# Adaptive-norm transformer block with attention, routed experts, gated mixers and feed-forward

A Trainium2 kernel in Tile, and a series of changes to it. Each change is traced through the code, then its result is given.

The kernel takes 256 tokens of 1024 features through an attention block, eight groups of routed experts, a second gated mixer and a feed-forward, with the residual stream held on chip. `Stream` brings weights in as 8 KiB-per-partition tiles on the sync queue in the order in which they were added, each into a named slot with one buffer, and hands them out. In the expert loop every group `g` uses eight gate-and-up weights for `pgu` and four down weights for `pd`, and `scatter` adds the result to `pacc`, which was seeded with the residual. A conditional block, `beyond`, handles experts that have more than 32 tokens. The framework derives all semaphores from the tile accesses, and a tile gets its slot only once the previous holder's accesses are over.

## The inputs

The reference program's inputs, by name, type and shape:

~~~text
x: float32 [1, 256, 1024]
c: float32 [1, 1024]
norm_mix_g: float32 [1, 1024]
norm_ffn_g: float32 [1, 1024]
norm_final_g: float32 [1024]
w_ada: float32 [1, 1024, 6144]
b_ada: float32 [1, 6144]
w_in: float32 [1, 1024, 2056]
b_fgate: float32 [1, 8]
w_pool: float32 [1, 4, 128, 128]
pool_scale: float32 [1, 512]
w_out: float32 [1, 1024, 1024]
w_router_group: float32 [1, 1024, 4]
b_router_group: float32 [1, 4]
w_router_expert: float32 [1, 4, 1024, 8]
b_router_expert: float32 [1, 4, 8]
w_expert_gate: float32 [1, 4, 8, 1024, 256]
w_expert_up: float32 [1, 4, 8, 1024, 256]
w_expert_down: float32 [1, 4, 8, 256, 1024]
norm1_g_2: float32 [1, 1024]
w_in_2: float32 [1, 1024, 5632]
b_gate_2: float32 [1, 2048]
lb_logits_2: float32 [2, 512]
hg_norm_g_2: float32 [1, 512]
w_o_sb_2: float32 [1, 512, 1024]
w_o_hg_2: float32 [1, 512, 1024]
w_out_2: float32 [1, 1024, 1024]
norm2_g_2: float32 [1, 1024]
w_ff1_2: float32 [1, 1024, 4096]
w_ff2_2: float32 [1, 4096, 1024]
final_g_2: float32 [1024]
~~~

## The kernel

This version passes the check below. Parts that the changes do not touch are left out, as marked.

~~~python
from contextlib import ExitStack
from itertools import chain
import numpy as np
import concourse.bass as bass
import concourse.tile as tile
from concourse import mybir
from concourse.bass import ds
F32 = mybir.dt.float32
F32R = mybir.dt.float32r
BF = mybir.dt.bfloat16
I32 = mybir.dt.int32
AF = mybir.ActivationFunctionType
OP = mybir.AluOpType
AX = mybir.AxisListType
PSUM = bass.MemoryType.PSUM
EPS = 1e-6
C_IO, C_TG, C_TE, C_SEL, C_PRC, C_N = 0, 32, 36, 44, 52, 116
V_C, V_GM, V_GF, V_G1, V_G2, V_BG, V_PS, V_HG, V_LB, V_BF, V_BR, V_BA, V_N = 0, 8, 16, 24, 32, 40, 56, 60, 64, 72, 73, 109, 157
def nb(tag):
    return {"f3": 3, "t5": 5}.get(tag, 4)
class Stream:
    def __init__(self, nc, look):
        self.nc, self.look = nc, look
        self.srcs, self.raw, self.n_load = [], {}, 0
        self.whole, self.halves, self.parts, self.slots = [], [], [], {}
        self.split_pool, self.pool_lo, self.held, self.late = None, False, 0, None
# ... lines 27 to 33 left out
    def load_to(self, n):
        while self.n_load < min(n, len(self.srcs)):
            src, slot = self.srcs[self.n_load]
            pool, tag = self.slots[slot]
            t = pool.tile([128, 2048], F32, name=f"w{slot}", tag=tag)
            self.nc.sync.dma_start(t, src)
            self.raw[self.n_load] = t
            self.n_load += 1
    def next(self):
        i = self.whole.pop(0)
        self.load_to(i + 1)
        return self.raw.pop(i)
    def split_to(self, n):
        nc = self.nc
        while len(self.parts) + self.held < n and self.halves:
            i, h = self.halves.pop(0)
            self.load_to(i + 1)
            w = self.raw[i][:, 1024 * h:1024 * h + 1024]
            if h:
                del self.raw[i]
            hi = self.split_pool.tile([128, 1024], F32R, name="whi")
            lo = self.split_pool.tile([128, 1024], F32R, name="wlo")
            nc.scalar.activation(hi, w, AF.Copy)
            low = lambda e, lo=lo, w=w, hi=hi: e.tensor_tensor(lo, w, hi.bitcast(F32), op=OP.subtract)
            if self.late is not None:
# ... lines 59 to 62 left out
    def flush(self):
        for f in self.late:
            f(self.nc.vector)
        self.late = None
    def unsplit(self):
        i = self.halves.pop(0)[0]
        self.halves.pop(0)
        self.load_to(i + 1)
        return self.raw.pop(i)
    def next2(self, ahead=True):
        self.split_to(1 + self.held)
        t = self.parts.pop(0)
        if ahead:
            self.split_to(self.look)
        return t
# ... lines 78 to 85 left out
def tile_kernel(tc, a, out):
    nc = tc.nc
    ctx = ExitStack()
    with ctx:
        ctx.enter_context(tc.manual_schedule())
        body(tc, nc, ctx, a, out)
LOOK, LOOK3 = 2, 3
SOME = (1, 1, 1, 1, 1, 3, 2, 2)
ND = 256
def body(tc, nc, ctx, a, out):
    ring = ctx.enter_context(tc.tile_pool(name="ring", bufs=1))
    hp_ = ctx.enter_context(tc.tile_pool(name="hp", bufs=1))
    cp = ctx.enter_context(tc.tile_pool(name="cp", bufs=1))
    def pad(pool, n):
        pool.tile([128, n // 4], F32, name="pad", bufs=1)
    pad(hp_, 288)
    V, S, G = nc.vector, nc.scalar, nc.gpsimd
    mm = nc.tensor.matmul
# ... lines 104 to 110 left out
    def sub(t, *ix):
        return tuple(x[ix] for x in t)
    xt = cp.tile([128, 2, 1024], F32, name="xt")
    nc.sync.dma_start(xt, a["x"])
    vec = cp.tile([128, V_N], F32, name="vec")
    nc.sync.dma_start(vec, a["vec"])
    cst = cp.tile([128, C_N], F32, name="cst")
    nc.sync.dma_start(cst, a["cst"])
    jp = cp.tile([128, 128], I32, name="jp")
    G.iota(jp, pattern=[[1, 128]], base=0, channel_multiplier=-1)
    ident = cp.tile([128, 128], F32, name="ident")
    V.tensor_scalar(ident, jp, 0, None, op0=OP.is_equal)
    lt = cp.tile([128, 128], F32, name="lt")
    V.tensor_scalar(lt, jp, 0, None, op0=OP.is_gt)
# ... lines 125 to 127 left out
    ring2 = p1.enter_context(tc.tile_pool(name="ring2", bufs=1))
    p1a = ExitStack()
    ctx.callback(p1a.close)
    wp = p1a.enter_context(tc.tile_pool(name="wp", bufs=LOOK + 1))
    q1 = p1a.enter_context(tc.tile_pool(name="q1", bufs=1))
    ps = p1a.enter_context(tc.tile_pool(name="ps", bufs=1, space=PSUM))
    pad(wp, 32)
    wf = q1.tile([128, 8, 8], F32, name="wf")
    nc.sync.dma_start(wf, a["w_f"])
    wpl = q1.tile([128, 4, 128], F32, name="wpl")
    wr = cp.tile([128, 8, 36], F32, name="wr")
    st = Stream(nc, LOOK)
    st.split_pool = wp
    st.slots.update({i: (ring if i < 4 else ring2, f"w{i}") for i in range(11)})
    st.slots.update({15: (hp_, "hT"), 16: (hp_, "hL")})
    plan = "a0-7 0-7 i0-4 0-4 b0-3 5-8 i5 9 b4 10 b5 5 i6 6 b6-7 7-8 c0 0 i7 1 c1-2 2-3 o0 8 c3 10 c4 5 c5 7 o1 0 c6 4 c7 2 o2 3 o3 10"
    src = {"a": (a["w_ada"][0], 0), "b": (a["w_ada"][1], 0), "c": (a["w_ada"][2], 0), "i": (a["w_in"], 1), "o": (a["w_out"], 1)}
    def span(x):
        lo, _, hi = x.partition("-")
        return range(int(lo), int(hi or lo) + 1)
# ... lines 148 to 152 left out
    ones = cp.tile([128, 1], F32, name="ones")
    V.memset(ones, 1.0)
    identb = q1.tile([128, 128], BF, name="identb")
    V.tensor_copy(identb, ident)
    cmb = q1.tile([128, 128], BF, name="cmb")
    V.tensor_scalar(cmb, lt, -1e30, None, op0=OP.mult)
    selb = q1.tile([128, 8], BF, name="selb")
    V.tensor_copy(selb, cst[:, C_SEL:C_SEL + 8])
    ltb = cp.tile([128, 128], BF, name="ltb")
    V.tensor_copy(ltb, lt)
    ones32 = q1.tile([128, 32], F32, name="ones32")
    V.memset(ones32, 1.0)
    onesb = cp.tile([128, 128], BF, name="onesb")
    V.memset(onesb, 1.0)
    cT = vec[:, V_C:V_C + 8]
    ce = q1.tile([128, 8], F32, name="ce")
# ... lines 169 to 171 left out
    cs = q1.tile([128, 8, 32], F32, name="cs")
# ... lines 173 to 175 left out
    lb = cp.tile([128, 4], F32, name="lb")
    olb = cp.tile([128, 4], F32, name="olb")
    le_ = q1.tile([128, 2, 4], F32, name="le_")
    V.tensor_tensor(lb, lbl[:, 0], lbl[:, 1], op=OP.max)
    V.tensor_tensor(le_, lbl, lb[:, None, :].to_broadcast([128, 2, 4]), op=OP.subtract)
    S.activation(le_, le_, AF.Exp)
    V.tensor_tensor(lb, le_[:, 0], le_[:, 1], op=OP.add)
# ... lines 183 to 185 left out
    def nat():
        S.preload_act_table_set("natural_log_exp_and_others")
    def inv_sqrt(dst, v, pool, n):
        w = pool.tile([128, n], F32, name="isw", bufs=2)
        u = pool.tile([128, n], F32, name="isu", bufs=2)
# ... lines 191 to 193 left out
        V.tensor_tensor(u, u, w, op=OP.mult)
        V.scalar_tensor_tensor(dst, u, 1.5, w, op0=OP.add, op1=OP.mult)
    def rms_scale(dst, src, pool, sq):
        ss = pool.tile([128, 2], F32, name="ss")
        for t in range(2):
            S.activation(sq[:, t], src[:, t], AF.Square, scale=1.0 / 32.0, accum_out=ss[:, t:t + 1])
        V.tensor_scalar(ss, ss, EPS, None, op0=OP.add)
        inv_sqrt(dst, ss, pool, 2)
    def scale_rows(dst, src, r, t):
        if t == 0:
            V.tensor_scalar(dst[:, t], src[:, t], r[:, t:t + 1], None, op0=OP.mult)
        else:
            S.activation(dst[:, t], src[:, t], AF.Copy, scale=r[:, t:t + 1])
    xn = cp.tile([128, 2, 1024], F32, name="xn")
    r1 = q1.tile([128, 2], F32, name="r1")
    rms_scale(r1, xt, q1, xn)
    for t in range(2):
        scale_rows(xn, xt, r1, t)
    def transposed(ps, tag, src):
        r = []
        for c2 in range(4):
            pt = ps.tile([128, 2, 256], F32, name="ptr", tag=tag, bufs=nb(tag))
# ... lines 216 to 222 left out
    modT = cp.tile([128, 6, 8], F32, name="modT")
    def ada_first():
        last = None
        for d in range(9):
            if d < 8:
                w = st.next()
                pa = ps.tile([128, 512], F32, name="pa", tag="m", bufs=2)
# ... lines 230 to 232 left out
                mr = q1.tile([128, 256], F32, name="mr", bufs=2)
# ... lines 234 to 241 left out
    def ada_next(g):
        j4 = lambda x: x.rearrange("p (j c) -> p j c", j=4)
        acc = j4(xn.rearrange("p t d -> p (t d)"))
        p = ps.tile([128, 512], F32, name="pa", tag="m", bufs=2)
# ... lines 246 to 256 left out
        mr = q1.tile([128, 512], F32, name="mr2")
        S.activation(mr, p, AF.Copy)
        yield
        p = ps.tile([128, 4, 128], F32, name="pa", tag="m", bufs=2)
# ... lines 261 to 265 left out
    def mod(m):
        return modT[:, m]
    wfh = q1.tile([128, 8, 8], F32R, name="wfh")
    wfl = q1.tile([128, 8, 8], F32R, name="wfl")
    V.tensor_copy(wfh, wf)
    V.tensor_tensor(wfl, wf, wfh.bitcast(F32), op=OP.subtract)
    def evac_split(pool, src, hi, lo, scale=1.0, bias=None, v=0):
        t = pool.tile([128, 256], F32, name="evt", bufs=3)
# ... lines 274 to 287 left out
    A1 = q1.tile([128, 8], F32, name="A1")
    hT = hp_.tile([128, 8, 256], F32R, name="hT", tag="hT")
    hL = hp_.tile([128, 8, 256], F32R, name="hL", tag="hL")
# ... lines 291 to 297 left out
    kT = q1.tile([128, 4, 256], F32, name="kT", tag="kT")
    vt = q1.tile([128, 2, 512], F32, name="vt")
    F3 = q1.tile([128, 256], BF, name="F3")
    G.memset(F3, 0.0)
    catH = q1.tile([128, 8, 256], F32R, name="catH")
    catL = q1.tile([128, 8, 256], F32R, name="catL")
    pf = ps.tile([128, 256], F32, name="pf", tag="a", bufs=4)
    for k in range(8):
        mmx(pf[0:8], (wfh[:, k], wfl[:, k]), (hT[:, k], hL[:, k]), start=(k == 0), stop=(k == 7))
    fz = q1.tile([8, 256], F32, name="fz", tag="mr", bufs=2)
    S.activation(fz, pf[0:8], AF.Identity, bias=vec[0:8, V_BF:V_BF + 1])
    fa = q1.tile([8, 256], F32, name="fa", tag="mr", bufs=2)
# ... lines 310 to 313 left out
    fF = q1.tile([8, 256], F32, name="fF")
# ... lines 315 to 319 left out
    def feat(w, dst, scale=1.0):
        p = ps.tile([128, 256], F32, name="pp", tag="a", bufs=4)
        for k in range(8):
            mmx(p, sub(w, slice(None), slice(128 * k, 128 * k + 128)), (hT[:, k], hL[:, k]), start=(k == 0), stop=(k == 7))
        S.activation(dst, p, AF.Copy, scale=scale)
    adas = chain(ada_next(1), ada_next(2))
    def some(n):
        for _ in range(n):
            next(adas, None)
# ... lines 329 to 331 left out
    for i in range(2):
        pv = [ps.tile([128, 256], F32, name="pv", tag="a", bufs=4) for t in range(2)]
# ... lines 334 to 343 left out
    def pooled(g):
        s = up[g]
        for i in range(g + 1):
            n = 1 << i
            s_ = q1.tile([128, 272], F32, name="s1") if i % 2 else scr2[:, 768:1040]
# ... lines 349 to 351 left out
        df = q1.tile([128, 16], F32, name="df")
# ... lines 353 to 355 left out
    def pool_end(g):
        V.scalar_tensor_tensor(up[g][:, 32:], sums.pop(g)[:, 32:], 1.0 / (2 << g), up[g][:, 32:], op0=OP.mult, op1=OP.subtract)
    def pool_out(g):
        p = ps.tile([128, 256], F32, name="ppo", tag="a", bufs=4)
        mm(p, wpl[:, g], up.pop(g)[:, 16:], start=True, stop=True)
        i = (6, 4, 3, 2)[g]
        evac_split(q1, p, catH[:, i], catL[:, i], vec[:, V_PS + g:V_PS + g + 1])
    scr = q1.tile([128, 2048], F32, name="scr", tag="scr")
    scr2 = q1.tile([128, 1040], F32, name="scr2", tag="scr2")
# ... lines 365 to 367 left out
    SL = (slice(256, 384), slice(0, 256))
    sc, mxs, prob, PT = {}, {}, {}, {}
    def scores(hp):
        pair = (2 * hp, 2 * hp + 1)
        for h in pair:
            sc[h] = ps.tile([128, 384], F32, name="s", tag="s", bufs=2)
# ... lines 374 to 378 left out
        for h in pair:
            for t in range(2):
                mm(sc[h][:, SL[t]], selb[0:96, h:h + 1].to_broadcast([96, 128]), F3[0:96, 0:128 * (t + 1)], start=False, stop=False)
        for h in pair:
            for t in range(2):
                mm(sc[h][:, 256 - 128 * t:384 - 128 * t], identb, cmb, start=False, stop=(t == 1))
        for h in pair:
            s_ = sc[h]
            mx = q1.tile([128, 4], F32, name="mx", bufs=4)
# ... lines 388 to 396 left out
    def normed(hp):
        for h in (2 * hp, 2 * hp + 1):
            mx, p_ = mxs.pop(h), prob[h]
            V.reciprocal(mx[:, 2:4], mx[:, 2:4])
            for t in range(2):
                V.tensor_scalar(p_[:, SL[t]], p_[:, SL[t]], mx[:, 2 + t:3 + t], None, op0=OP.mult)
    def turned(hp):
        for h in (2 * hp, 2 * hp + 1):
            p_ = prob.pop(h)
            pt = ps.tile([128, 384], F32, name="pT", tag="a", bufs=4)
            nc.tensor.transpose(pt[:, 0:128], p_[:, 256:384], ident)
            nc.tensor.transpose(pt[:, 128:256], p_[:, 0:128], ident)
            nc.tensor.transpose(pt[:, 256:384], p_[:, 128:256], ident)
            PT[h] = PTs[h % 2]
            if h % 2:
                V.tensor_copy(PT[h], pt)
            else:
                S.activation(PT[h], pt, AF.Copy)
    def values(hp):
        po = ps.tile([128, 256], F32, name="po", tag="a", bufs=4)
        for t in range(2):
            for j in range(2):
                h = 2 * hp + j
                mm(po[64 * j:64 * j + 64, 128 * t:], vt[:, t, 64 * h:64 * h + 64], PT[h][:, 256 * t:256 + 128 * t],
                   start=(t == 0), stop=(t == 1))
        i = (0, 1, 5, 7)[hp]
        evac_split(q1, po, catH[:, i], catL[:, i])
    for i in range(4):
# ... lines 425 to 434 left out
        up[3 - i] = q1.tile([128, 272], F32, name="up", bufs=2)
# ... lines 436 to 443 left out
    def rows_of(ps, tag, m, dst):
        pgs = []
        for h in range(2):
            p = ps.tile([128, 4, 128], F32, name="pgb", tag=tag, bufs=4)
            for c in range(4):
                nc.tensor.transpose(p[:, c], mod(m)[:, 4 * h + c:4 * h + c + 1].to_broadcast([128, 128]), ident)
            pgs.append(p)
        yield
        for h, p in enumerate(pgs):
            S.activation(dst[:, 512 * h:512 * h + 512], p.rearrange("p c d -> p (c d)"), AF.Copy)
        yield
    ss2 = cp.tile([128, 2, 2], F32, name="ss2")
    def residual(acc, gain, dst, h, t, pool, ss):
        c = slice(512 * h, 512 * h + 512)
        m = pool.tile([128, 512], F32, name="rm", tag=("vt", "kT")[t])
        if gain is not None:
            V.tensor_tensor(m, acc, gain[:, c], op=OP.mult)
            V.tensor_tensor(dst[:, t, c], dst[:, t, c], m, op=OP.add)
        else:
            V.tensor_tensor(dst[:, t, c], acc, dst[:, t, c], op=OP.add)
        return lambda: S.activation(m, dst[:, t, c], AF.Square, scale=1.0 / 32.0, accum_out=ss[:, t, h:h + 1])
    def row_product(ps, tag, actT, n_k, st, hook=None, last=0):
        acc = [ps.tile([128, 512], F32, name="acc", tag=tag, bufs=nb(tag)) for _ in range(2)]
        n_u = n_k // 2
        def part(u, w, t):
            for k in (2 * u, 2 * u + 1):
                mmx(acc[t], sub(actT, slice(None), k, slice(128 * t, 128 * t + 128)),
                    sub(w, slice(None), slice(512 * (k % 2), 512 * (k % 2) + 512)), start=(k == 0), stop=(k == n_k - 1))
# ... lines 472 to 486 left out
    def row_norm(ss, pool, r, n=2):
        ms = pool.tile([128, n], F32, name="ms", bufs=2)
        V.scalar_tensor_tensor(ms, ss[:, :, 0], EPS, ss[:, :, 1], op0=OP.add, op1=OP.add)
        inv_sqrt(r, ms, pool, n)
        return r
    A2 = cp.tile([128, 8], F32, name="A2")
    SH2 = mod(3)
    def token_block(pool, ps, tag, h2T, t):
        for b in range(2):
            pt = ps.tile([128, 4, 128], F32, name="pn", tag=tag, bufs=4)
            for c in range(4):
                d = 4 * b + c
                nc.tensor.transpose(pt[:, c], xn[:, t, 128 * d:128 * d + 128], ident)
            for c in range(4):
                d = 4 * b + c
                o = h2T[:, d, 128 * t:128 * t + 128]
                if b:
                    S.activation(o, pt[:, c], AF.Identity, scale=A2[:, d:d + 1], bias=SH2[:, d:d + 1])
                else:
                    V.tensor_scalar(o, pt[:, c], A2[:, d:d + 1], SH2[:, d:d + 1], op0=OP.mult, op1=OP.add)
    xT = []
    def turned1(t, h):
        pt = ps.tile([128, 4, 128], F32, name="pn", tag="a", bufs=4)
        for c in range(4):
            d = 4 * h + c
            nc.tensor.transpose(pt[:, c], xt[:, t, 128 * d:128 * d + 128], ident)
        o = xT[0][:, 4 * h:4 * h + 4, 128 * t:128 * t + 128]
        if t:
            S.activation(o, pt, AF.Copy)
        else:
            V.tensor_copy(o, pt)
    gbf = cp.tile([128, 1024], F32, name="gbf", tag="gbf")
    br = q1.tile([128, 36], F32, name="br")
    pb = ps.tile([128, 36], F32, name="pb", tag="s", bufs=2)
    pl = ps.tile([128, 2, 36], F32, name="pl", tag="s", bufs=2)
    def logits(t, ks):
        for k in ks:
            mm(pl[:, t], xT[0][:, k, 128 * t:128 * t + 128], wr[:, k], start=(k == 0), stop=(k == 7))
    units = iter(range(4))
    gb = []
    def between():
# ... lines 528 to 531 left out
        elif n == 1:
            pool_out(0)
            values(3)
            gb.append(q1.tile([128, 1040], F32, name="gb", tag="scr2")[:, 0:1024])
            list(rows_of(ps, "a", 2, gb[0]))
        some(1)
    acc = row_product(ps, "a", (catH, catL), 8, st, between)
    for t in range(2):
        residual(acc[t], gb[0], xt, 0, t, q1, ss2)()
    step = []
    def after(acc=None):
        n = len(step)
        step.append(n)
        if n == 0:
            V.scalar_tensor_tensor(A2, mod(4), 1.0, vec[:, V_GF:V_GF + 8], op0=OP.add, op1=OP.mult)
            for k in range(8):
                mm(pb, SH2[:, k:k + 1].to_broadcast([128, 128]), wr[:, k], start=(k == 0), stop=(k == 7))
            V.tensor_tensor(br, pb, vec[:, V_BR:V_BR + 36], op=OP.add)
            V.tensor_tensor(wr, wr, A2[:, :, None].to_broadcast([128, 8, 36]), op=OP.mult)
        elif n == 1:
            xT.append(q1.tile([128, 2048], F32, name="x1T", tag="scr").rearrange("p (d t) -> p d t", d=8))
            turned1(0, 0)
            turned1(1, 0)
        elif n == 3:
            residual(acc[0], gb[0], xt, 1, 0, q1, ss2)()
        elif n == 4:
            turned1(0, 1)
            logits(0, range(8))
    acc = row_product(ps, "a", (catH, catL), 8, st, after, 2)
    residual(acc[1], gb[0], xt, 1, 1, q1, ss2)()
    logits(1, range(4))
    gate5 = rows_of(ps, "a", 5, gbf)
    next(gate5)
    turned1(1, 1)
    logits(1, range(4, 8))
    r2 = row_norm(ss2, q1, cp.tile([128, 2], F32, name="r2"))
    next(gate5)
    L = cp.tile([128, 2, 36], F32, name="L")
    for t in range(2):
        V.scalar_tensor_tensor(L[:, t], pl[:, t], r2[:, t:t + 1], br, op0=OP.mult, op1=OP.add)
    for t in range(2):
        S.activation(xn[:, t], xt[:, t], AF.Copy, scale=r2[:, t:t + 1])
    p1a.close()
    p2 = ExitStack()
    ctx.callback(p2.close)
    pr = ExitStack()
    ctx.callback(pr.close)
    ring3 = pr.enter_context(tc.tile_pool(name="ring3", bufs=1, side="right", reuse_waits="tile"))
    extra = (11, 12, 13, 14, 17)
    st.slots.update({i: (ring3, f"w{i}") for i in extra})
    n_pre = len(st.srcs)
    slots = [9, 15, 16, 5, 7, 2, 1, 0, 3, 6, 4, 8, 10]
    n_s, n_x = len(slots), len(extra)
    n = 0
    for g in range(8):
        for i in range(12):
            slot = extra[n - n_s] if n_s <= n < n_s + n_x else slots[(n if n < n_s else n - n_s - n_x) % n_s]
            st.add(a["w_gu"][g, i] if i < 8 else a["w_dn"][g, i - 8], False, slot)
            n += 1
    n = 0
    for name in ("w_in2", "w_o", "w_out2", "w_ff"):
        for i in range(a[name].shape[0]):
            st.add(a[name][i], True, (2, 1, 0, 3)[n % 4])
            n += 1
    q2 = p2.enter_context(tc.tile_pool(name="q2", bufs=1, reuse_waits="tile"))
    def rt(shape, name, dt=F32):
        return q2.tile([128] + shape, dt, name=name)
    def bc(x, n):
        return x[:, :, None].to_broadcast([128, 2, n])
    def first_best(src, shape, weights, name):
        n = shape[-1]
# ... lines 603 to 607 left out
        yield o, m
        V.tensor_tensor(o, src, m[..., None].to_broadcast(full), op=OP.is_equal)
        yield
        for w in (weights[:, None, :], weights[:, None, None, :]):
            if len(w.shape) == len(full):
                V.tensor_tensor(o, o, w.to_broadcast(full), op=OP.mult)
        yield
        V.tensor_reduce(b, o, axis=AX.X, op=OP.max)
        yield
        V.tensor_tensor(o, o, b[..., None].to_broadcast(full), op=OP.is_equal)
    lg = L[:, :, 0:4]
    LE = L[:, :, 4:36].rearrange("p t (g e) -> p t g e", g=4)
# ... lines 620 to 634 left out
    S.activation(ed, ed, AF.Exp)
    og8 = og[:, :, :, None].to_broadcast([128, 2, 4, 8])
    wt = rt([2, 2, 4], "wt")
    def weights():
# ... lines 639 to 649 left out
    pm = p2.enter_context(tc.tile_pool(name="pm", bufs=1, space=PSUM, reuse_waits="tile"))
    pacc = [[pm.tile([128, 512], F32, name="y", tag="y", bufs=4) for h in range(2)] for t in range(2)]
    for t in range(2):
        for h in range(2):
            mm(pacc[t][h], ident, xt[:, t, 512 * h:512 * h + 512], start=True, stop=False)
    sv = selb2.rearrange("p t g e -> p t (g e)")
    prk = pm.tile([128, 3, 32], F32, name="prk", tag="t", bufs=4)
    mm(prk[:, 0], ltb, sv[:, 0], start=True, stop=True)
    mm(prk[:, 1], onesb, sv[:, 0], start=True, stop=False)
    mm(prk[:, 1], ltb, sv[:, 1], start=False, stop=True)
    mm(prk[:, 2], onesb, sv[:, 0], start=True, stop=False)
    mm(prk[:, 2], onesb, sv[:, 1], start=False, stop=True)
    for o, i in ((o1, 0), (o2, 1)):
        V.tensor_tensor(o, o, wt[:, i][..., None].to_broadcast([128, 2, 4, 8]), op=OP.mult)
    val = rt([2, 32], "val")
    V.scalar_tensor_tensor(val, prk[:, 0:2], 1.0, sv, op0=OP.add, op1=OP.mult)
# ... lines 666 to 672 left out
    def gather(g):
        P = slot_of[g] = q2.tile([128, 2, 4, 32], F32, name="P", bufs=2)
        vb = val[:, :, 4 * g:4 * g + 4]
        V.tensor_tensor(P, vb[:, :, :, None].to_broadcast([128, 2, 4, 32]),
                        cst[:, None, None, C_IO:C_IO + 32].to_broadcast([128, 2, 4, 32]), op=OP.is_equal)
        Pf = P.rearrange("p t e c -> p t (e c)")
        hg[g] = q2.tile([128, 8, 128], F32, name="hg", tag="hg", bufs=2)
        pgs = []
        for b in range(2):
            pg = pm.tile([128, 4, 128], F32, name="pg", tag="t", bufs=4)
            for d in range(4):
                for t in range(2):
                    mm(pg[:, d], xn[:, t, 512 * b + 128 * d:512 * b + 128 * d + 128], Pf[:, t], start=(t == 0), stop=(t == 1))
            pgs.append(pg)
        if g == 0:
            V.tensor_tensor(comb, o1, o2, op=OP.add)
            V.tensor_reduce(most, prk[:, 2], axis=AX.X, op=OP.max)
            V.tensor_copy(mosti, most)
        for b, pg in enumerate(pgs):
            for d in range(4):
                c = 4 * b + d
                if b:
                    S.activation(hg[g][:, c], pg[:, d], AF.Identity, scale=A2[:, c:c + 1], bias=SH2[:, c:c + 1])
                else:
                    V.tensor_scalar(hg[g][:, c], pg[:, d], A2[:, c:c + 1], SH2[:, c:c + 1], op0=OP.mult, op1=OP.add)
    def spread(g):
        P = slot_of.pop(g)
        Pw = q2.tile([128, 2, 4, 32], F32, name="Pw", bufs=2)
        cb = cv[:, :, 4 * g:4 * g + 4]
        V.tensor_tensor(Pw, P, cb[:, :, :, None].to_broadcast([128, 2, 4, 32]), op=OP.mult)
        pt = pm.tile([128, 256], F32, name="ppw", tag="t", bufs=4)
        for t in range(2):
            nc.tensor.transpose(pt[:, 128 * t:128 * t + 128], Pw[:, t].rearrange("p e c -> p (e c)"), ident)
        pw[g] = q2.tile([128, 256], F32, name="pw", bufs=2)
        V.tensor_copy(pw[g], pt)
    gather(0)
    st.load_to(n_pre + n_s + n_x)
    gain = q2.tile([128, 1024], F32, name="gain")
    grow = q2.tile([1, 1024], F32, name="grow")
    nc.scalar.dma_start(grow, a["gain"][0:1])
    onesf = q2.tile([128, 128], F32, name="onesf")
    V.memset(onesf, 1.0)
    def scatter(g, h, o):
        for t in range(2):
            mm(pacc[t][h], pw[g][:, 128 * t:128 * t + 128], o, start=False, stop=(g == 7))
    ss3 = cp.tile([128, 2, 2], F32, name="ss3")
    ss4 = cp.tile([128, 2, 2], F32, name="ss4")
    def gained(h, t):
        V.tensor_tensor(xt[:, t, 512 * h:512 * h + 512], pacc[t][h], gain[:, 512 * h:512 * h + 512], op=OP.mult)
    def squares3(h, t):
        jk = q2.tile([128, 512], F32, name="jk", tag="O", bufs=3)
        S.activation(jk, pacc[t][h], AF.Square, scale=1.0 / 32.0, accum_out=ss3[:, t, h:h + 1])
    def turn(ps, tag, h, t, x_, gcol):
        pt = ps.tile([128, 4, 128], F32, name="ptr", tag=tag, bufs=nb(tag))
        for c in range(4):
            d = 4 * h + c
            nc.tensor.transpose(pt[:, c], xt[:, t, 128 * d:128 * d + 128], ident)
        g = vec[:, gcol + 4 * h:gcol + 4 * h + 4]
        def out():
            V.tensor_tensor(x_, pt, g[:, :, None].to_broadcast([128, 4, 128]), op=OP.mult)
        return out
    def split(h, t, x_, hi, lo, v):
        o = (slice(None), slice(4 * h, 4 * h + 4), slice(128 * t, 128 * t + 128))
        S.activation(hi[o], x_, AF.Copy)
        (V if v else G).tensor_tensor(lo[o], x_, hi[o].bitcast(F32), op=OP.subtract)
    def beyond():
        rv = nc.values_load(mosti[0:1, 0:1], min_val=0, max_val=256)
        with tc.If(rv > 32):
            with tc.tile_pool(name="qo", bufs=1, side="right", reuse_waits="tile") as qo:
                cov = qo.tile([128, 2, 32], F32, name="cov")
                V.scalar_tensor_tensor(cov, val, 31.5, cv, op0=OP.is_ge, op1=OP.mult)
                h2T = qo.tile([128, 8, 256], F32, name="h2T")
                for t in range(2):
                    token_block(qo, pm, "t", h2T, t)
                with tc.For_i(0, 8, 1) as gi:
                    for j in range(4):
                        pgu = [pm.tile([128, 256], F32, name="pguo", tag="t", bufs=4) for _ in range(4)]
                        for kh in range(2):
                            w = qo.tile([128, 4, 512], F32, name="wo", tag="wo")
                            nc.gpsimd.dma_start(w, a["w_gu"][ds(gi, 1), 4 * kh:4 * kh + 4, :, 512 * j:512 * j + 512].rearrange("o k p c -> p (o k) c"))
                            for k in range(4):
                                for m in range(4):
                                    mm(pgu[m], w[:, k, 128 * m:128 * m + 128], h2T[:, 4 * kh + k],
                                       start=(kh + k == 0), stop=(kh == 1 and k == 3))
                        sg = qo.tile([128, 512], F32, name="sg")
                        ao = qo.tile([128, 2, 256], F32, name="ao")
                        for f in range(2):
                            x_ = sg[:, 256 * f:256 * f + 256]
                            S.activation(x_, pgu[f], AF.Silu)
                            V.tensor_tensor(ao[:, f], pgu[2 + f], x_, op=OP.mult)
                        w = qo.tile([128, 2, 2, 512], F32, name="wo", tag="wo")
                        for f in range(2):
                            for h in range(2):
                                nc.gpsimd.dma_start(w[:, f, h], a["w_dn"][ds(gi, 1), 2 * h + f, :, 512 * j:512 * j + 512].rearrange("o p c -> p (o c)"))
                        for t in range(2):
                            for h in range(2):
                                py = pm.tile([128, 512], F32, name="pyo", tag="t", bufs=4)
                                for f in range(2):
                                    mm(py, ao[:, f, 128 * t:128 * t + 128], w[:, f, h], start=(f == 0), stop=(f == 1))
                                c = slice(512 * h, 512 * h + 512)
                                V.tensor_tensor(sg, py, gbf[:, c], op=OP.mult)
                                V.tensor_scalar(sg, sg, cov[:, t, j:j + 1], None, op0=OP.mult)
                                mm(pacc[t][h], ident, sg, start=False, stop=False)
                    nx = qo.tile([128, 2, 32], F32, name="nx")
                    V.tensor_copy(nx, cov)
                    V.tensor_copy(cov[:, :, 0:28], nx[:, :, 4:32])
    xg = xn.rearrange("p t (d m) -> p (t d) m", m=256)
    O = {}
    for g in range(8):
        pgu = pm.tile([128, 512], F32, name="pgu", tag="t", bufs=4)
# ... lines 783 to 789 left out
        act = q2.tile([128, 256], F32, name="act", bufs=2)
        S.activation(act, pgu[:, 0:256], AF.Silu)
        V.tensor_tensor(act, pgu[:, 256:512], act, op=OP.mult)
        if g == 2:
            pr.close()
            st.load_to(n_pre + 44)
            beyond()
            wp3 = ctx.enter_context(tc.tile_pool(name="wp3", bufs=LOOK3 + 1, side="right", reuse_waits="tile"))
            st.split_pool, st.look = wp3, LOOK3
            for h in range(2):
                pt = pm.tile([128, 512], F32, name="pgn", tag="t", bufs=4)
                mm(pt, onesf[0:1], grow[:, 512 * h:512 * h + 512], start=True, stop=True)
                S.activation(gain[:, 512 * h:512 * h + 512], pt, AF.Copy)
# ... lines 803 to 811 left out
        pt = pm.tile([128, 2, 128], F32, name="pat", tag="t", bufs=4)
        for f in range(2):
            nc.tensor.transpose(pt[:, f], act[:, 128 * f:128 * f + 128], ident)
        aT = q2.tile([128, 2, 128], F32, name="aT", bufs=2)
        V.tensor_copy(aT, pt)
        for h in range(2):
            pd = pm.tile([128, 512], F32, name="pd", tag="t", bufs=4)
# ... lines 819 to 828 left out
            if (g, h) == (7, 1):
                st.load_to(st.n_load + 4)
                outs = [turn(pm, "t", 0, t, xg[:, 0:4, 128 * t:128 * t + 128], V_G1) for t in range(2)]
            O[g, h] = q2.tile([128, 512], F32, name="O", bufs=3)
            V.tensor_tensor(O[g, h], pd, gbf[:, 512 * h:512 * h + 512], op=OP.mult)
    hT = hp_.tile([128, 8, 256], F32R, name="hT", tag="hT")
    hL = hp_.tile([128, 8, 256], F32R, name="hL", tag="hL")
    w = st.unsplit()
    wh, wl = (st.split_pool.tile([128, 2, 512], F32R, name=n) for n in ("whi", "wlo"))
    w_ = w.rearrange("p (i c) -> p i c", i=2)[:, :, 512:1024]
    S.activation(wh, w_, AF.Copy)
    G.tensor_tensor(wl, w_, wh.bitcast(F32), op=OP.subtract)
    scatter(7, 1, O.pop((7, 1)))
    for f in outs:
        f()
    for t in range(2):
        gained(1, t)
        squares3(1, t)
    p2.close()
    p1.close()
    p3 = ExitStack()
    ctx.callback(p3.close)
    q3 = p3.enter_context(tc.tile_pool(name="q3", bufs=1, reuse_waits="tile"))
# ... lines 852 to 854 left out
    q4 = p4.enter_context(tc.tile_pool(name="q4", bufs=1, reuse_waits="tile"))
    pq = p3.enter_context(tc.tile_pool(name="pq", bufs=1, space=PSUM, side="right", reuse_waits="tile"))
    hgm = q4.tile([128, 450], I32, name="hgm")
# ... lines 858 to 870 left out
    def feat3(w, act, k0=0, n_k=8):
        p = pq.tile([128, 256], F32, name="pp", tag="f3", bufs=3)
# ... lines 873 to 876 left out
    def token_rows(dst):
        for i in range(2):
            pv = pq.tile([128, 2, 256], F32, name="pv", tag="f3", bufs=3)
# ... lines 880 to 888 left out
            def out(pv=pv, c=slice(256 * i, 256 * i + 256)):
                for t in range(2):
                    S.activation(dst[:, t, c], pv[:, t], AF.Copy, scale=r34[:, t:t + 1])
            later(out)
            yield
    H = (hT, hL)
# ... lines 895 to 902 left out
    for i in range(2):
        early.append(pq.tile([128, 2, 256], F32, name="pe", tag="t5", bufs=5)[:, 0])
# ... lines 905 to 910 left out
    nones = q4.tile([128, 128], F32, name="nones")
    G.memset(nones, -1.0)
    def split1(h, t, e):
        split(h, t, xg[:, 4 * h:4 * h + 4, 128 * t:128 * t + 128], hT, hL, e)
# ... lines 915 to 919 left out
    def squares4(h, t):
        x_ = xt[:, t, 512 * h:512 * h + 512]
        jk = q4.tile([128, 512], F32, name="jk", tag=("vt", "kT")[h])
# ... lines 923 to 933 left out
    v34 = cp.tile([128, 2, 2], F32, name="v34")
    r34 = cp.tile([128, 2, 2], F32, name="r34")
# ... lines 936 to 940 left out
    dg = q4.tile([128, 2, 128], F32, name="dg", tag="sp")
    for t in range(2):
        V.tensor_scalar(dg[:, t], ident, r34[:, t:t + 1], -1.0, op0=OP.mult, op1=OP.mult)
    rb = cp.tile([128, 256], F32, name="rb")
    def scaled():
        for t in range(2):
            V.tensor_scalar(xt[:, t], xt[:, t], r3[:, t:t + 1], None, op0=OP.mult)
    def product():
# ... lines 949 to 954 left out
        if i == 2:
            prb = pq.tile([128, 256], F32, name="prb", tag="t5", bufs=5)
# ... lines 957 to 959 left out
    gq = q4.tile([128, 4, 256], F32, name="gq", tag="gq")
    gk = q4.tile([128, 4, 256], F32, name="gk")
    gb_ = q4.tile([128, 4, 256], F32, name="gb_")
    iv = q4.tile([128, 2, 512], F32, name="iv")
    sg = q4.tile([128, 4, 256], F32, name="sg")
    qT = q4.tile([128, 4, 256], F32, name="qT2")
    kT = q4.tile([128, 4, 256], F32, name="kT2")
    vt = q4.tile([128, 2, 512], F32, name="vt2")
    gA = q3.tile([128, 8, 256], F32, name="gA", tag="gA")
    gB = q3.tile([128, 8, 256], F32, name="gB", tag="gB")
    pad(q4, 992)
    osH = q4.tile([128, 4, 256], F32R, name="osH")
    osL = q4.tile([128, 4, 256], F32R, name="osL")
    def f_raw(h):
        p = product()
        def out():
            z = q4.tile([128, 256], F32, name="sgt", bufs=2)
            V.tensor_tensor(z, p, rb, op=OP.mult)
            return lambda: gates(z)
        def gates(z):
            S.activation(gb_[:, h], z, AF.Sigmoid)
            S.activation(gk[:, h], z, AF.Sigmoid, scale=-1.0)
            return end
        def end():
            V.tensor_scalar(gb_[:, h], gb_[:, h], olb[:, h:h + 1], lb[:, h:h + 1], op0=OP.mult, op1=OP.add)
            V.tensor_scalar(gk[:, h], gk[:, h], olb[:, h:h + 1], None, op0=OP.mult)
        later(out)
    def silu(dst):
        p = product()
        def out():
            z = q4.tile([128, 256], F32, name="sgt", bufs=2)
            V.tensor_tensor(z, p, rb, op=OP.mult)
            return lambda: sigmoid(z)
        def sigmoid(z):
            S.activation(dst, z, AF.Sigmoid)
            return lambda: V.tensor_tensor(dst, z, dst, op=OP.mult)
        later(out)
    def plain(dst, scale=None):
        p = product()
        if scale:
# ... lines 1000 to 1005 left out
        def out():
            V.tensor_tensor(g, p, rb, op=OP.mult)
            if direct:
                return lambda: S.activation(g, g, AF.Sigmoid, bias=vec[:, V_BG + i:V_BG + i + 1])
# ... lines 1010 to 1013 left out
    kt = q4.tile([128, 4, 256], F32, name="kt", tag="kt")
    qt = q4.tile([128, 4, 256], F32, name="qt", tag="qt")
    b = q4.tile([128, 4, 256], F32, name="b")
    AT = q4.tile([128, 2, 4, 128], F32, name="AT")
    AX_ = q4.tile([128, 4, 128], F32, name="AX_")
# ... lines 1019 to 1022 left out
    def h_sums():
        nat()
        S.activation(fl(gb_), fl(gb_), AF.Ln)
        V.tensor_tensor_scan(fl(b), fl(qt), fl(gb_), 0.0, op0=OP.mult, op1=OP.add)
        G.memset(qt, 0.0)
    def pairs(k_, q_, t, tq=None):
        p = pq.tile([128, 4, 128], F32, name="pA", tag="t5", bufs=5)
# ... lines 1030 to 1033 left out
    def h_same():
        p = pq.tile([128, 4, 4], F32, name="pA", tag="t5", bufs=5)
        x_ = q4.tile([128, 4, 4], F32, name="same")
# ... lines 1037 to 1042 left out
    def lvv(x, lv):
        return fl(x).rearrange("p (n o m) -> p n o m", o=2, m=1 << lv)
# ... lines 1045 to 1064 left out
    def h_pairs(lv):
        m = 1 << lv
        p = pq.tile([128, 8, 64], F32, name="pB", tag="t5", bufs=5)
# ... lines 1068 to 1078 left out
    eB = q4.tile([128, 4, 2], F32, name="eB")
    def h_diff_x():
        S.activation(eB, c4(b)[:, :, 1:3, 63], AF.Exp)
        G.tensor_tensor(c4(e)[:, :, 1], c4(b)[:, :, 1, 63:64].to_broadcast([128, 4, 64]), c4(b)[:, :, 1], op=OP.subtract)
# ... lines 1083 to 1089 left out
    def h_pairs_x():
        p = pairs(kt, qt, 0, 1)
        yield
        S.activation(AX_, p, AF.Copy)
    hpo = []
    sh = q4.tile([128, 2, 4], F32, name="sh")
    rh = q4.tile([128, 2, 4], F32, name="rh")
    def h_out():
        for t in range(2):
            p = pq.tile([128, 4, 128], F32, name="pO", tag="t5", bufs=5)
# ... lines 1100 to 1105 left out
        sq = q4.tile([128, 128], F32, name="sq")
# ... lines 1107 to 1116 left out
    def h_gated(h):
        if h == 0:
            oh.append(q4.tile([128, 4, 256], F32R, name="ohH", tag="kt"))
            oh.append(q4.tile([128, 4, 256], F32R, name="ohL", tag="qt"))
        p = pq.tile([128, 256], F32, name="pOt", tag="t5", bufs=5)
# ... lines 1122 to 1124 left out
        t_ = q4.tile([128, 256], F32, name="sgt", bufs=2)
# ... lines 1126 to 1130 left out
    nui_, nones_ = (q4.tile([128, 128], F32R, name=n) for n in ("nui", "nones_"))
    def rounded():
        V.scalar_tensor_tensor(nui_, ident, -1.0, lt, op0=OP.add, op1=OP.add)
        V.tensor_copy(nones_, nones)
    def diag(x):
        return x.rearrange("p h (c t) -> p h c t", t=128)[:, :, 0::2]
    sp, lw = {}, {}
    def s_logits(hp):
        zs = []
        for j in range(2):
            z = pq.tile([128, 384], F32, name="z", tag="t5", bufs=5)
# ... lines 1142 to 1146 left out
        l = q4.tile([128, 2, 384], F32, name="l", tag="l")
# ... lines 1148 to 1151 left out
        x_ = q4.tile([128, 2, 384], F32, name="sp", tag="sp")
        lw[hp] = q4.tile([128, 2, 384], F32, name="lw", bufs=2)
# ... lines 1154 to 1158 left out
        hi = q4.tile([128, 2, 384], F32R, name="spH", tag="l")
        lo = cp.tile([128, 2, 384], F32R, name="spL", tag="gbf")
# ... lines 1161 to 1163 left out
    def s_weights(hp):
        c0 = pq.tile([128, 2, 256], F32, name="c", tag="t5", bufs=5)
        c1 = pq.tile([128, 2, 128], F32, name="c", tag="t5", bufs=5)
# ... lines 1167 to 1176 left out
    def s_values(hp):
        po = pq.tile([128, 256], F32, name="po2", tag="t5", bufs=5)
# ... lines 1179 to 1186 left out
    def raw_gates(i):
        for j in (2 * i, 2 * i + 1):
            g = (gA, gB)[j // 8][:, j % 8]
            S.activation(g, g, AF.Sigmoid, bias=vec[:, V_BG + j:V_BG + j + 1])
# ... lines 1191 to 1200 left out
    def at(slot, f, *args):
        side.setdefault(slot, []).append((f, args))
# ... lines 1203 to 1241 left out
    mH = hp_.tile([128, 8, 256], F32R, name="mH", tag="hT")
    mL = hp_.tile([128, 8, 256], F32R, name="mL", tag="hL")
    def branch_sb(f, w):
        p = feat3(w, (osH, osL), 4 * (f % 2), 4)
        later(lambda: V.tensor_tensor(gA[:, f], p, gA[:, f], op=OP.mult))
    def branch_hg(f, w):
        p = feat3(w, oh, 4 * (f % 2), 4)
        def out():
            V.tensor_tensor(gB[:, f], p, gB[:, f], op=OP.mult)
            V.tensor_tensor(gB[:, f], gA[:, f], gB[:, f], op=OP.add)
            return lambda: lambda: split
        def split():
            S.activation(mH[:, f], gB[:, f], AF.Copy)
            G.tensor_tensor(mL[:, f], gB[:, f], mH[:, f].bitcast(F32), op=OP.subtract)
# ... lines 1256 to 1266 left out
    ss5 = cp.tile([128, 2, 2], F32, name="ss5")
    ss6 = cp.tile([128, 2, 3], F32, name="ss6")
    G.memset(ss6[:, 0, 1:2], 0.0)
    nH = q3.tile([128, 8, 256], F32R, name="nH", tag="gA")
    nL = q3.tile([128, 8, 256], F32R, name="nL", tag="gB")
    def turn2(h, t, add=None):
        x_ = (q5 if h + t == 2 else q4).tile([128, 4, 128], F32, name="xg", tag=("gq", "gk", "sg", "xg")[2 * h + t])
# ... lines 1274 to 1299 left out
    q5 = p3.enter_context(tc.tile_pool(name="q5", bufs=1, reuse_waits="tile"))
    pad(q5, 64)
    gain = q5.tile([128, 1024], F32, name="gain2")
    nc.scalar.dma_start(gain, a["gain"][1:2].to_broadcast([128, 1024]))
    hid = {}
    def ff1(b, first=0):
        aH = q5.tile([128, 8, 256], F32R, name="aH", bufs=2)
        aL = q5.tile([128, 8, 256], F32R, name="aL", bufs=2)
        def split(f, s):
            S.activation(aH[:, f], s, AF.Copy)
            G.tensor_tensor(aL[:, f], s, aH[:, f].bitcast(F32), op=OP.subtract)
        def out(f, p):
            r = q5.tile([128, 256], F32, name="re", bufs=3)
            s = q5.tile([128, 256], F32, name="rs", bufs=3)
# ... lines 1314 to 1316 left out
        def half(p, w, h):
            for k in range(4 * h, 4 * h + 4):
                mmx(p, sub(w, slice(None), slice(128 * k, 128 * k + 128)), (nH[:, k], nL[:, k]), start=(k == 0), stop=(k == 7))
        early = []
        for f in range(first):
            w = st.next2(False)
            st.held = f + 1
            early.append((pq.tile([128, 256], F32, name="pp", tag="f3", bufs=3), w))
# ... lines 1325 to 1337 left out
    def ff2(b):
        act = hid.pop(b)
        if b == 0:
            facc.extend([pq.tile([128, 512], F32, name="fy", tag="t5", bufs=5) for h in range(2)] for t in range(2))
# ... lines 1342 to 1374 left out
        for c in range(2):
            p = pq.tile([128, 256], F32, name="pp", tag="f3", bufs=3)
# ... lines 1377 to 1390 left out
    f2 = cp.tile([128, 2], F32, name="f2")
    ov = out.rearrange("(t p) d -> p t d", p=128)
    def squares(t, c, m, n):
        jk = q5.tile([128, 512], F32, name="jk", bufs=2)
        S.activation(jk[:, 0:m], xt[:, t, c:c + m], AF.Square, scale=1.0 / 32.0, accum_out=ss6[:, t, n:n + 1])
    def add(p, t, c, n=None, gain=None):
        m = p.shape[-1]
        o = xt[:, t, c:c + m]
# ... lines 1399 to 1403 left out
    def scale(t):
        v = cp.tile([128, 5], F32, name="v6", bufs=2)
# ... lines 1406 to 1453 left out
    def cols(v):
        return v.reshape(-1, 128).T
    def tiles(w, c):
        k, n = w.shape
        return w.reshape(k // 128, 128, n // c, c).transpose(2, 1, 0, 3).reshape(n // c, 128, -1)
    def feats(w):
        k, n = w.shape
        return w.reshape(k // 128, 128, n // 256, 2, 128).transpose(2, 1, 3, 0, 4).reshape(n // 256, 128, -1)
    def halves(w):
        k, n = w.shape
        return w.reshape(k // 512, 4, 128, 2, n // 2).transpose(3, 0, 2, 1, 4).reshape(k // 256, 128, -1)
# ... lines 1465 to 1503 left out
def kernel(**inputs):
# ... lines 1505 to 1508 left out
    aps = {k: nc.dram_tensor("in_" + k, v.shape, mybir.dt.from_np(v.dtype), kind="ExternalInput").ap() for k, v in arrays.items()}
    out = nc.dram_tensor("out", (256, 1024), F32, kind="ExternalOutput").ap()
# ... lines 1511 to 1515 left out
~~~

## The check

Each version is built for the chip and then run in the instruction-level simulator with its race detector on. The run must end, and the outputs must be finite and agree with the reference within bounds. A version can fail by a data race (a PSUM bank conflict among them), a semaphore race, a deadlock, NaN or inf, wrong values, a read of memory that it has not written, or a refusal by the build. The simulator fills memory that was never written with NaN and refuses most reads of bytes that still belong to an earlier tile. Tile gives a tile its slot at its first write; tiles of one tag take their slots in the order in which the code first writes them, while other ready work may be reordered; a deadlock over slots is found when the kernel is built.

## Change 1, to the kernel above

~~~diff
--- before.py
+++ after.py
@@ -707,11 +707,8 @@
         V.tensor_copy(pw[g], pt)
     gather(0)
     st.load_to(n_pre + n_s + n_x)
-    gain = q2.tile([128, 1024], F32, name="gain")
-    grow = q2.tile([1, 1024], F32, name="grow")
-    nc.scalar.dma_start(grow, a["gain"][0:1])
-    onesf = q2.tile([128, 128], F32, name="onesf")
-    V.memset(onesf, 1.0)
+    grow = q2.tile([8, 128], F32, name="grow")
+    nc.scalar.dma_start(grow, a["gain"][0:1].rearrange("o (c n) -> (o c) n", c=8))
     def scatter(g, h, o):
         for t in range(2):
             mm(pacc[t][h], pw[g][:, 128 * t:128 * t + 128], o, start=False, stop=(g == 7))
@@ -778,6 +775,7 @@
                     V.tensor_copy(cov[:, :, 0:28], nx[:, :, 4:32])
     xg = xn.rearrange("p t (d m) -> p (t d) m", m=256)
     O = {}
+    xt = cp.tile([128, 2, 1024], F32, name="x2", tag="xt")
     for g in range(8):
         pgu = pm.tile([128, 512], F32, name="pgu", tag="t", bufs=4)
         for k in range(8):
@@ -796,10 +794,13 @@
             beyond()
             wp3 = ctx.enter_context(tc.tile_pool(name="wp3", bufs=LOOK3 + 1, side="right", reuse_waits="tile"))
             st.split_pool, st.look = wp3, LOOK3
+            gp = p2.enter_context(tc.tile_pool(name="gp", bufs=1, side="right", reuse_waits="tile"))
+            gain = gp.tile([128, 1024], F32, name="gain")
             for h in range(2):
-                pt = pm.tile([128, 512], F32, name="pgn", tag="t", bufs=4)
-                mm(pt, onesf[0:1], grow[:, 512 * h:512 * h + 512], start=True, stop=True)
-                S.activation(gain[:, 512 * h:512 * h + 512], pt, AF.Copy)
+                pt = pm.tile([128, 4, 128], F32, name="pgn", tag="t", bufs=4)
+                for c in range(4):
+                    mm(pt[:, c], ident[0:8, 4 * h + c:4 * h + c + 1].to_broadcast([8, 128]), grow, start=True, stop=True)
+                S.activation(gain[:, 512 * h:512 * h + 512], pt.rearrange("p c d -> p (c d)"), AF.Copy)
         if g == 7:
             nat()
         if g:
~~~

The change rebinds `xt` to a second `cp` tile, `x2`, under tag `xt`, loads `grow` as eight rows, and builds `gain` in a late right-side pool `gp` through columns of `ident`. Two things are to be checked: whether every read of the first `xt` precedes the first write of `x2` and `x2` is written before it is read, and whether column `4*h+c` of `ident` selects the matching `grow` row.

The first `xt` has its name as tag, so both tiles use the one 8 KiB slot `xt` of `cp`. Its last printed reads are the copies into `xn` and the four seeds `mm(pacc[t][h], ident, xt[:, t, 512 * h:512 * h + 512], start=True, stop=False)`, all ahead of the rebinding. From there `pacc` carries the residual. `gained` writes `x2` from sums that end at `stop=(g == 7)`, so it follows the seeds. `turn`, `squares4` and `scaled` look `xt` up when called, and no call moves; ahead of `gained` they would already have met the bare residual in the kernel above.

Row r of `grow` holds gains 128r to 128r+127. `ident[0:8, j]` is 1 on partition j alone, so with K = 8 the product puts row `4 * h + c` on all partitions of `pt[:, c]`, columns 512h+128c of `gain`. The four outputs share one bank; by the Trainium skill (PSUM — Partial Sum Buffer) a first matmul clears bits, not data, and nothing accumulates. `pr.close()` frees 40 KiB; `wp3` and `gp` take 36.

Verdict: it passes the check.

Result: the version passed the check.

## Change 2, on top of change 1

~~~diff
--- before.py
+++ after.py
@@ -110,7 +110,7 @@
             mm(out_, l[1], r[0], start=False, stop=stop)
     def sub(t, *ix):
         return tuple(x[ix] for x in t)
-    xt = cp.tile([128, 2, 1024], F32, name="xt")
+    xt = cp.tile([128, 2, 1024], F32, name="xt", tag="xt")
     nc.sync.dma_start(xt, a["x"])
     vec = cp.tile([128, V_N], F32, name="vec")
     nc.sync.dma_start(vec, a["vec"])
@@ -139,7 +139,7 @@
     st = Stream(nc, LOOK)
     st.split_pool = wp
     st.slots.update({i: (ring if i < 4 else ring2, f"w{i}") for i in range(11)})
-    st.slots.update({15: (hp_, "hT"), 16: (hp_, "hL")})
+    st.slots.update({15: (hp_, "hT"), 16: (hp_, "hL"), 18: (cp, "xt")})
     plan = "a0-7 0-7 i0-4 0-4 b0-3 5-8 i5 9 b4 10 b5 5 i6 6 b6-7 7-8 c0 0 i7 1 c1-2 2-3 o0 8 c3 10 c4 5 c5 7 o1 0 c6 4 c7 2 o2 3 o3 10"
     src = {"a": (a["w_ada"][0], 0), "b": (a["w_ada"][1], 0), "c": (a["w_ada"][2], 0), "i": (a["w_in"], 1), "o": (a["w_out"], 1)}
     def span(x):
@@ -577,8 +577,8 @@
     pr = ExitStack()
     ctx.callback(pr.close)
     ring3 = pr.enter_context(tc.tile_pool(name="ring3", bufs=1, side="right", reuse_waits="tile"))
-    extra = (11, 12, 13, 14, 17)
-    st.slots.update({i: (ring3, f"w{i}") for i in extra})
+    extra = (11, 12, 13, 14, 17, 18, 19)
+    st.slots.update({i: (ring3, f"w{i}") for i in extra if i != 18})
     n_pre = len(st.srcs)
     slots = [9, 15, 16, 5, 7, 2, 1, 0, 3, 6, 4, 8, 10]
     n_s, n_x = len(slots), len(extra)
~~~

The change adds stream slots 18 and 19 to `extra`, placing slot 18 under tag `xt` in `cp` between the two `xt` tiles and slot 19 in `ring3`. Two things are to be checked: whether slot 18's weight is loaded after the first `xt`'s last read and consumed before `gained` writes `x2`, and whether each shifted reuse in `slots` follows the consumption of its previous weight at every `load_to`.

Slot 18 is `extra[5]`, so it goes to weight 13 + 5 = 18, `w_gu[1, 6]`, with 8 KiB like `xt`. `st.load_to(n_pre + n_s + n_x)` loads weights up to 19 and stands behind the seeds of `pacc`, the last printed read of the first `xt`. Weight 18 is used in `pgu` of g = 1, while `gained` needs sums that end at `stop=(g == 7)`. The tag passes from `xt` to weight 18 to `x2`, with readers ahead of each next writer.

From n = 20 the slot is `slots[(n - 20) % 13]`: weights 20 to 32 follow n − 20, later ones n − 13. Before the change weights 18 to 30 followed n − 18 and later ones n − 13, so none of these loads waits for a later weight than it did. At `st.load_to(n_pre + 44)` weight 43 follows 30, and 0 to 31 are already in `pgu` or `pd`. The four loads after weight 95 take slots 2, 1, 0, 3, last held by 90 to 93: gate-and-up weights and the down weights of h = 0, read before (7, 1). Weights 13 to 19 end in g = 1, ahead of `pr.close()`. Slot 19 adds the 8 KiB that `q2` gave up.

Verdict: it passes the check.

Result: the version passed the check.

## Change 3, on top of change 2

~~~diff
--- before.py
+++ after.py
@@ -790,7 +790,7 @@
         V.tensor_tensor(act, pgu[:, 256:512], act, op=OP.mult)
         if g == 2:
             pr.close()
-            st.load_to(n_pre + 44)
+            st.load_to(n_pre + 46)
             beyond()
             wp3 = ctx.enter_context(tc.tile_pool(name="wp3", bufs=LOOK3 + 1, side="right", reuse_waits="tile"))
             st.split_pool, st.look = wp3, LOOK3
~~~

The change makes the `load_to` call at `g == 2`, ahead of `beyond()`, issue two more weight loads, up to `n_pre + 46`. Two things are to be checked: whether the weights whose slots the two added loads take have their last reads in code ahead of that call, and whether those loads can complete without waiting on work placed behind the `tc.If` in `beyond`.

In the version it starts from, `n_s` is 13 and `n_x` is 7, so weight n, from n = 20, takes `slots[(n - 20) % 13]` and, from n = 33, follows weight n − 13. The call now also loads n = 44 and 45. By then g = 0 and 1 have used 24 weights, and `act` has read the `pgu` of g = 2, which used eight more: 0 to 31. Weight 44 takes `slots[11]`, slot 8, after weight 31, whose reads lie ahead. Weight 45 takes `slots[12]`, slot 10, after weight 32, `w_dn[2, 0]`. That weight multiplies `aT` into `pd`, and both are written below the `if g == 2` block.

Slot 10 of `ring2` has one buffer, and weight 32, loaded earlier, holds it. The load of 45 waits for weight 32's release. The release waits for the `pd` product. That product stands behind `beyond()`, whose `tc.If(rv > 32)` is scheduled as one unit that outside work does not enter. The block stands behind the load of 45. The circle is closed over one slot, so the build finds a deadlock.

Verdict: it deadlocks.

Result: the version deadlocked.

~~~text
DeadlockException: Deadlock detected!
Tile w10_2003 (needed by I-2004, InstDMACopy from kernel.py::39) is waiting for a slot of tag 'w10' (without tag= or offset=, a tile's tag is its name) of pool 'ring2' (bufs=1); all of that tag's slots are held by w10_1977.
If the tiles on a line above must be live at the same time, raise bufs= for their tag or give some of them another tag.
  line 1512, in kernel: with tile.TileContext(nc) as tc:
~~~
